# A change to a kernel

A Trainium2 kernel in raw Bass. Each change is traced through the code before it is run; then its result is given, and at the end why.

## The inputs

From the reference program:

~~~python
D_MODEL = 1024
BATCH = 1
SEQ = 256
DEPTH = 1
MEM_LEN = 256
GLA_HEADS = 4
GLA_DK = 64
GLA_DV = 128
GLA_RANK = 16
GLA_TAU = 16.0
GLA_CHUNK = 64
GLA_QK = GLA_HEADS * GLA_DK
GLA_V = GLA_HEADS * GLA_DV
FOX_HEADS = 4
FOX_HD = 128
FOX_W = FOX_HEADS * FOX_HD
FOX_BLOCK = 128
MEM_HEADS = 4
MEM_HD = 128
MEM_W = MEM_HEADS * MEM_HD
N_BRANCH = 3
BRANCH_W = 512
D_FF = -(-8 * D_MODEL // (3 * 256)) * 256
EPS = 1e-6
IN_SIZES = (GLA_QK, GLA_QK, GLA_V, GLA_V, GLA_RANK,
            FOX_W, FOX_W, FOX_W, FOX_HEADS,
            MEM_W,
            N_BRANCH * D_MODEL)
IN_WIDTH = sum(IN_SIZES)
IN_OFFSETS = tuple(int(o) for o in np.cumsum(IN_SIZES)[:-1])
DEPTH_2 = 2
N_MIXERS = 2
NORM_EPS = 1e-6
NEG = -1e30
D_FF_2 = 4 * D_MODEL
RET_HEADS = 4
RET_DK = D_MODEL // RET_HEADS
RET_DV = 2 * RET_DK
RET_CHUNK = 128
RET_THETA = 10000.0
RET_IN = 2 * RET_HEADS * RET_DK + 2 * RET_HEADS * RET_DV
MOBA_HEADS = 8
MOBA_DH = D_MODEL // MOBA_HEADS
MOBA_BLOCK = 256
def setup_inputs(seed=0):
    out = dict(first_inputs(seed))
    for name, value in second_inputs(seed + 1).items():
        if name != "x":
            out[name + "_2"] = value
    return out
def setup_inputs(seed=0):
    import zlib
    import numpy as np
    out = dict(_drawn_inputs(seed))
    spreads = {}
    factors = {'g_gla_out': 35.448,
     'b_fox_f': 26.056,
     'g_fox_q': 104.588,
     'g_fox_k': 107.333,
     'g_mem': 8.0,
     'g_mem_q': 8.0,
     'g_mem_k': 8.0,
     'ln_mlp_post_1_2': 21.488,
     'b_gla_a': 3.072,
     'g_ffn': 8.0,
     'ln_mix_post_0_2': 42.184,
     'ln_mlp_pre_0_2': 37.408,
     'ln_mlp_post_0_2': 40.816,
     'ln_mix_pre_1_2': 3.489,
     'ln_mix_post_1_2': 44.016,
     'ln_mix_pre_0_2': 4.31,
     'ln_mlp_pre_1_2': 8.0}
    for name, (base, spread) in spreads.items():
        noise = np.random.default_rng([zlib.crc32(name.encode()), seed]).standard_normal(out[name].shape)
        drawn = base * np.exp(spread * noise) if base else spread * noise
        out[name] = __import__('jax').numpy.asarray(drawn.astype(out[name].dtype))
    for name, factor in factors.items():
        out[name] = (out[name] * factor).astype(out[name].dtype)
    return out
~~~

## The kernel

This version passes the check below. Parts that the changes do not touch are left out, as marked.

~~~python
from contextlib import ExitStack
import numpy as np
import concourse.bass as bass
from concourse import mybir
F32 = mybir.dt.float32
F32R = mybir.dt.float32r
U32 = mybir.dt.uint32
EXP_AND_LN = 6
ALU = mybir.AluOpType
ACT = mybir.ActivationFunctionType
AX = mybir.AxisListType
P = 128
TOK = 256
D = 1024
DK = D // P
# ... lines 16 to 18 left out
FFN = 2816
FFK = FFN // P
MLP = 4096
MLPK = MLP // P
HD = 128
RING = 4
GK = 4
A_UNITS = ["mk", "mv", "mq", "gqk", "gv", "gg", "fq", "fk", "fv"]
BRANCHES = ["mem", "gla", "fox"]
GATES = [f"gate_{b}{n}" for n in range(2) for b in BRANCHES]
def plan():
    G, U, kts = {}, {}, []
    def unit(name, widths):
        U[name] = len(U)
        G[name] = len(kts)
# ... lines 34 to 43 left out
    for n in range(FFN // 256):
        unit(f"ffn{n}", [4, 4])
# ... lines 46 to 61 left out
    for n in range(2):
        unit(f"down1_{n}", [4] * 8)
    return G, U, kts
G, U, KTS = plan()
NG = len(KTS)
# ... lines 67 to 75 stand in the diff
    return drain
DRAIN = plan_drain()
TOGETHER = [("branch_gla1", "branch_fox1"), ("wout0", "wout1"), ("mobao0", "mobao1")]
def reads(name, t):
# ... lines 80 to 86 left out
BRANCH_ROW = {"gla": 0, "fox": 1, "mem": 2}
def plan_aux():
    plan, used = {}, [0] * 4
    def use(name, banks, first=0):
        for b, bank in enumerate(banks):
            used[bank] += 1
            plan[(name, first + b)] = (bank, used[bank])
# ... lines 94 to 115 left out
    use("fkT", [2, 3])
    use("gyT", [0, 1])
    use("fsc", [0, 1, 2, 3])
    use("fpT", [0, 1, 2, 3])
# ... lines 120 to 126 stand in the diff
    use("rqT1", [2, 3])
    use("rkT0", [0, 1])
    use("rkT1", [2, 3])
    use("rsc", [0, 1, 2, 3])
# ... lines 131 to 153 left out
NORMS = {key: n + 1 for n, key in enumerate(
# ... lines 155 to 173 left out
    at = 0
# ... lines 175 to 223 left out
def build(nc, wstream, x_in, mem_in, cpack, gpack, wsmall, w_a2, b_a, b_fox, b_gate, post, rett, mobat, dmask, out):
    ctx = ExitStack()
    with ctx:
        KB = 1024
        BASE = 16640
        def at(name, shape, kb, dt=F32):
            return nc.alloc_sbuf_tensor_at(name, shape, dt, offset=BASE + int(kb * KB))
        raw = at("raw", [P, RING, GK, C], 0)
        Wh = at("Wh", [P, RING, GK, C], 32, F32R)
        Wl = at("Wl", [P, RING, GK, C], 64, F32R)
        x = at("x", [P, 2, D], 96)
        xT = at("xT", [P, DK, 2, TOK], 104, F32R)
        xTh, xTl = xT[:, :, 0, :], xT[:, :, 1, :]
# ... lines 237 to 240 left out
        R = 131
# ... lines 242 to 262 left out
        wsm = at("wsm", [P, DK, 20], R + 40)
        wsmh = at("wsmh", [P, DK, 20], R + 40.75, F32R)
        wsml = at("wsml", [P, DK, 20], R + 41.5, F32R)
# ... lines 266 to 278 left out
        gexp = at("gexp", [P, 2, C], R + 68)
        go = at("go", [P, 2, C], R + 72)
        mrows = at("mrows", [P, 2, D], R + 52)
        sq = at("sq", [P, 2, C], 127)
        ffTh = at("ffTh", [P, FFK, TOK], R, F32R)
# ... lines 284 to 289 stand in the diff
        rqT = at("rqT", [P, 8, TOK], R + 16)
        rkT = at("rkT", [P, 8, TOK], R + 24)
        ryTh = at("ryTh", [P, 16, TOK], R + 16, F32R)
        RV = at("RV", [P, 4, 2, C], R + 32, F32R)
        RVl = at("RVl", [P, 4, 2, C], R + 48, F32R)
# ... lines 295 to 323 left out
        ps = [ctx.enter_context(nc.psum_tensor(f"ps{i}", [P, C], F32)) for i in range(4)]
        aux = [ctx.enter_context(nc.psum_tensor(f"aux{i}", [P, C], F32)) for i in range(4)]
        def K(name, a=0, b=None):
            o, w = CONST[name]
            return cst[:, o + a:o + (w if b is None else b)]
# ... lines 329 to 331 left out
        def S(name, a=0, b=None):
            o, w = SCAL[name]
            return sc[:, o + a:o + (w if b is None else b)]
        ident = K("ident")
        sems = {}
        def sem(name):
            if name not in sems:
                sems[name] = ctx.enter_context(nc.semaphore(name))
            return sems[name]
        landed = [sem(f"landed{i}") for i in range(RING)]
        hi_ready = sem("hi_ready")
        lo_ready = sem("lo_ready")
        gran_used = sem("gran_used")
        half_done = sem("half_done")
# ... lines 346 to 352 left out
        def wait_unit(eng, name, t):
            if t == 0:
                eng.wait_ge(half_done, U[name] + 1)
            else:
                eng.wait_ge(gran_used, GEND[name])
        def wait_drained(eng, name, t):
            eng.wait_ge(drained[DRAIN[name][0]], reads(name, t))
        def ss_count(p, n, t):
            return 2 * t + n + 1 if p == "p4" else 2 * n + t + 1
# ... lines 362 to 367 stand in the diff
            k, n = AUX[(name, b)]
            eng.wait_ge(aux_ready[k], n)
            return aux[k]
        def wait_read(eng, name, b=0):
            k, n = AUX[(name, b)]
            eng.wait_ge(aux_free[k], n)
        def free(ins, name, b=0):
            return ins.then_inc(aux_free[AUX[(name, b)][0]], 1)
        @block.sync
        def _(sp):
# ... lines 378 to 389 left out
            with sp.Fori(1, NG // RING) as i:
                for j in range(RING):
                    sp.wait_ge(lo_ready, i * RING + (j + 1 - RING))
                    sp.dma_start(raw[:, j, :, :], by_ring[i, j]).then_inc(landed[j], 16)
            for g in range(NG // RING * RING, NG):
                sp.wait_ge(lo_ready, g + 1 - RING)
# ... lines 396 to 402 left out
        def _(pool):
            def power(key, n):
                pool.wait_ge(sem("norm_var"), NORMS[key])
                nc.gpsimd.tensor_tensor(S(f"{key}_rstd", 0, n), S(f"{key}_var", 0, n),
                                        K("minus_half").broadcast_to([P, n]), ALU.pow).then_inc(sem("norm_rstd"), 1)
            def per_head(rows):
                return rows[:, :, :].rearrange("p t (h d) -> p (t h) d", d=HD)
            def times_head(rows, key):
                pool.wait_ge(sem("norm_rstd"), NORMS[key])
                v = per_head(rows)
                return nc.gpsimd.tensor_tensor(v, v, S(f"{key}_rstd").unsqueeze(2).broadcast_to([P, 8, HD]), ALU.mult)
            def head_norm(key, unit, rows, before):
                wait_drained(pool, unit, 1)
                if before:
                    pool.wait_ge(sem("norm_var"), NORMS[before])
                nc.gpsimd.tensor_tensor(sq[:, :, :], rows[:, :, :], rows[:, :, :], ALU.mult).then_inc(sem(f"{key}_sq"), 1)
# ... lines 419 to 433 left out
            for e in range(3):
                nc.gpsimd.tensor_tensor(gla_e[:, 1 + e, :, :], gla_e[:, 1 + e, :, :],
                                        GQK[:, :, 0:256] if e == 0 else GQK[:, :, 256:512],
                                        ALU.mult).then_inc(sem("gla_in"), 1)
# ... lines 438 to 445 left out
            nc.gpsimd.tensor_tensor(GG[:, :, :], GG[:, :, :], gexp[:, :, :], ALU.mult).then_inc(sem("gg_silu"), 1)
            pool.wait_ge(sem("fox_in"), 16)
            masks = K("tri_mask").unsqueeze(1).broadcast_to([P, 4, P])
            nc.gpsimd.tensor_tensor(fox_past[:, 0, :, :], fox_past[:, 1, :, :], masks, ALU.add).then_inc(sem("fox_table"), 1)
            nc.gpsimd.tensor_tensor(fox_past[:, 2, :, :], fox_past[:, 2, :, :], masks, ALU.add).then_inc(sem("fox_table"), 1)
            for t in range(2):
                wait_read(pool, "o", t)
            pool.wait_ge(sem("norm_var"), NORMS["mq"])
            nc.gpsimd.tensor_tensor(sq[:, :, :], go[:, :, :], go[:, :, :], ALU.mult).then_inc(sem("go_sq"), 1)
            power("go", 8)
            pool.wait_ge(sem("gg_silu"), 1)
            nc.gpsimd.tensor_tensor(GG[:, :, :], go[:, :, :], GG[:, :, :], ALU.mult).then_inc(sem("go_gated"), 1)
# ... lines 458 to 460 left out
            def bias(k):
                if k >= 2:
                    wait_drained(pool, GATES[k - 2], 1)
                c0 = BRANCH_ROW[BRANCHES[k % 3]] * D + k // 3 * C
                pool.dma_start(grow[:, (k % 2) * C:(k % 2 + 1) * C], b_gate[:, c0:c0 + C].broadcast_to([P, C]))\
                    .then_inc(sem(f"bias{k % 2}"), 16)
            wait_drained(pool, "fk", 1)
            pool.wait_ge(sem("norm_var"), NORMS["fq"])
            nc.gpsimd.tensor_tensor(sq[:, :, :], FK[:, :, :], FK[:, :, :], ALU.mult).then_inc(sem("fk_sq"), 1)
            pool.wait_ge(sem("norm_var"), NORMS["fk"])
            bias(0)
            bias(1)
            power("fk", 8)
            times_head(FK, "fk").then_inc(sem("fk_unit"), 1)
            for k in range(2, 6):
                bias(k)
            power("x1", 2)
            def swiglu(n, count):
                pool.wait_ge(sem("lsig_ready"), count + 2)
                gup = gu[:, n % 2, :, 0:256]
                nc.gpsimd.tensor_tensor(gup, gup, gu[:, n % 2, :, 256:512], ALU.mult).then_inc(sem("ff_prod"), 1)
# ... lines 482 to 491 stand in the diff
            pool.dma_start(rdm[:, :, :], dmask).then_inc(sem("rdm_in"), 16)
            for h in range(4):
                wait_drained(pool, f"ret{8 + h}", 1)
                pool.wait_ge(sem("rg_rec"), h + 1)
                nc.gpsimd.tensor_tensor(RG[:, h, :, :], RG[:, h, :, :], rge[:, :, :], ALU.mult).then_inc(sem("rg_silu"), 1)
# ... lines 497 to 499 left out
            pool.dma_start(grow[:, :], post[0:1, :].broadcast_to([P, D])).then_inc(sem("post_in"), 16)
            def after_mix(p, xk, nxt):
                for t in range(2):
                    pool.wait_ge(sem(f"{p}_var"), t + 1)
                    nc.gpsimd.tensor_tensor(S(f"{p}_rstd", t, t + 1), S(f"{p}_var", t, t + 1),
                                            K("minus_half"), ALU.pow).then_inc(sem(f"{p}_rstd"), 1)
                if nxt is not None:
                    pool.wait_ge(drained["dve"], nxt[1])
                    pool.dma_start(grow[:, :], post[nxt[0]:nxt[0] + 1, :].broadcast_to([P, D])).then_inc(sem("post_in"), 16)
                    if xk == "x4":
                        power(xk, 2)
            def squares(m):
                def one(n):
                    pool.wait_ge(drained["act"], 2 * n + (DRAIN[f"up{m}_0"][1] + 2))
                    h = hrow[:, n, :, :]
                    nc.gpsimd.tensor_tensor(h, h, h, ALU.mult).then_inc(sem(f"h{m}_rows"), 1)
# ... lines 516 to 520 left out
            pool.wait_ge(gran_used, G["moba0"])
# ... lines 522 to 525 left out
            def rope(k, unit, rows, key):
# ... lines 527 to 530 left out
                for m, (half, f) in enumerate(((0, cos), (1, sin), (1, cos), (0, sin))):
                    nc.gpsimd.tensor_tensor(btmp[:, m, :, :, :], halves[half], f, ALU.mult).then_inc(sem("rope_part"), 1)
                pool.wait_ge(sem("rope_part"), 4 * k + 4)
                nc.gpsimd.tensor_tensor(halves[0], btmp[:, 0, :, :, :], btmp[:, 1, :, :, :], ALU.subtract).then_inc(sem("rope_half"), 1)
                nc.gpsimd.tensor_tensor(halves[1], btmp[:, 2, :, :, :], btmp[:, 3, :, :, :], ALU.add).then_inc(sem(key), 1)
# ... lines 536 to 544 left out
        def _(pe):
# ... lines 546 to 563 left out
            def bank_read(name):
                def wait(t):
                    if U[name] >= 2:
                        wait_drained(pe, UNITS[U[name] - 2], t)
# ... lines 568 to 571 left out
            def product(name, operand, before=None, leave=0, bank_free=None):
                th, tl = operand
                for g in range(G[name], GEND[name] - leave):
                    if before and g - G[name] in before:
                        before[g - G[name]]()
                    granule(g % RING, g + 1, th, tl, kts_of(name, g), U[name] % 2, g == G[name], g == GEND[name] - 1,
                            bank_free or bank_read(name))
            def tile_by_tile(steps, before, steps0=None, ready=None):
                assert len(steps) <= RING
                for t in range(2):
                    for k, (name, g, (th, tl)) in enumerate(steps0 if steps0 and t == 0 else steps):
                        if (t, k) in before:
                            before[(t, k)]()
                        if t == 0:
                            pe.wait_ge(lo_ready, g + 1)
                        if g == G[name]:
                            bank_read(name)(t)
                        mm = half_granule(g % RING, th, tl, kts_of(name, g), U[name] % 2, t, g == G[name], g == GEND[name] - 1,
                                          ready if t == 0 and name == steps[0][0] else None)
                        if t == 1:
                            mm.then_inc(gran_used, 1)
                        elif g == GEND[name] - 1:
                            mm.then_inc(half_done, 1)
            def steps_of(names, operand, last=RING):
                all_of = [(n, g, operand) for n in names for g in range(G[n], GEND[n])]
                return all_of[-last:]
            def open_aux(name, b=0):
                k, n = AUX[(name, b)]
                if n > 1:
                    pe.wait_ge(aux_free[k], n - 1)
                return aux[k]
            def done(ins, name, b=0):
                ins.then_inc(aux_ready[AUX[(name, b)][0]], 1)
            def turn(name, b, blocks):
                o = open_aux(name, b)
                for at, src in blocks:
                    tr = nc.tensor.transpose(o[0:src.shape[1], at:at + P], src, ident)
                done(tr, name, b)
# ... lines 610 to 612 left out
            def turn_tile(name, rows, ready, t):
                for b in range(2):
                    ready(t, b)
                    turn(name, 2 * t + b, [(j * P, rows[:, t, (4 * b + j) * P:(4 * b + j + 1) * P]) for j in range(4)])
            def next_tile(name, rows, ready, t):
# ... lines 618 to 626 stand in the diff
                    wait_read(pe, name, b)
            def keep_warm(count):
                for _ in range(count):
                    nc.tensor.matmul(bank("mv", 0), warm[:, 0:P], warm[:, :], start=True, stop=True)
            def first_unit():
                for g in range(2):
                    for half in range(2):
                        if half == 0:
                            pe.wait_ge(sem("lo_half"), g + 1)
                        else:
                            pe.wait_ge(lo_ready, g + 1)
                        wait_operand("memT", (2 * g + half,))
                        for j in (2 * half, 2 * half + 1):
                            for t in range(2):
                                for q, (a, w) in enumerate(((memTh, Wh), (memTh, Wl), (memTl, Wh))):
                                    mm = nc.tensor.matmul(bank("mk", t), a[:, 4 * g + j, t * P:(t + 1) * P], w[:, g, j, :],
                                                          start=(g == 0 and j == 0 and q == 0), stop=(g == 1 and j == 3 and q == 2))
                                if g == 1 and j == 3 and t == 0:
                                    mm.then_inc(half_done, 1)
                    mm.then_inc(gran_used, 1)
# ... lines 647 to 661 left out
            def narrow():
# ... lines 663 to 666 left out
                for k in range(DK):
                    nc.tensor.matmul(o[0:20, :], wsmh[:, k, :], xT[:, k, :, :], start=(k == 0), stop=False, skip_group_check=True)
                    mm = nc.tensor.matmul(o[0:20, 0:TOK], wsml[:, k, :], xTh[:, k, :], start=False, stop=(k == DK - 1),
                                          skip_group_check=True)
# ... lines 671 to 696 left out
                mm = nc.tensor.matmul(o[:, 4:8], K("ones"), S("lf", 0, 4), start=False, stop=True, skip_group_check=True)
# ... lines 698 to 757 left out
            for c in (1, 2, 3):
                t, half = c // 2, c % 2
                i0 = t * P + 64 * half
                for pr in range(2):
                    at0 = (2 * t + pr) * P
                    for odd in range(2):
                        r = 64 * odd
                        mm = nc.tensor.matmul(of[odd][64 * half:64 * half + 64, at0:at0 + P], gqT[r:r + 64, pr, i0:i0 + 64],
                                              state[r:r + 64, c - 1, pr, :], start=False, stop=(half == 1),
                                              skip_group_check=True)
# ... lines 768 to 838 left out
            def added(name):
                return lambda t, b: wait_drained(pe, name, t)
            tile_by_tile([("branch_gla1", G["branch_gla1"], yT["gla"]), ("branch_fox1", G["branch_fox1"], yT["fox"])],
                         {(1, 1): next_tile("mgT", merged, merged_ready, 0)})
            tile_by_tile(steps_of(["wout0", "wout1"], (xTh, xTl)),
                         {(0, 0): half_ready("mgT", 0), (0, 1): half_ready("mgT", 1),
                          (0, 2): next_tile("mgT", merged, merged_ready, 1),
                          (1, 0): half_ready("mgT", 2), (1, 1): half_ready("mgT", 3), (1, 2): next_tile("x1T", x, added("wout1"), 0)})
            def ff_unit(n, i=None, between=None):
                name = f"ffn{n}"
                def read_out(t):
                    d = reads(f"ffn{n}", t) - 4
                    pe.wait_ge(drained["act"], d if i is None else i * 4 + d)
                for q in range(2):
                    g = G[name] + q
                    if q and between:
                        between()
                    granule(g % RING, g + 1 if i is None else i * 4 + (g + 1), xTh, xTl, range(4 * q, 4 * q + 4),
                            U[name] % 2, q == 0, q == 1, read_out)
            def ff_turned(n, i=None):
                pe.wait_ge(sem("ff_h"), n + 1 if i is None else i * 2 + (n + 1))
                k, use = AUX[(f"ffT{n}", 0)]
                pe.wait_ge(aux_free[k], use - 1 if i is None else i + (use - 1))
                for kk in range(2):
                    for t in range(2):
# ... lines 864 to 885 stand in the diff
            def turn_rot(name, rows, key, j):
                pe.wait_ge(sem(key), j + 1)
                for b in range(2):
                    turn(f"{name}{j}", b, [(kk * TOK + t * P, rows[:, t, j * C + (2 * b + kk) * P:j * C + (2 * b + kk + 1) * P])
                                           for kk in range(2) for t in range(2)])
            turn_rot("rqT", RQ, "rq_rot", 0)
            product("ret3", (xTh, xTl))
            turn_rot("rqT", RQ, "rq_rot", 1)
            product("ret4", (xTh, xTl))
            turn_rot("rkT", RK, "rk_rot", 0)
            product("ret5", (xTh, xTl))
            turn_rot("rkT", RK, "rk_rot", 1)
            product("ret6", (xTh, xTl))
# ... lines 899 to 901 left out
            for h in range(4):
                o = open_aux("rsc", h)
# ... lines 904 to 907 left out
                done(mm, "rsc", h)
            product("ret7", (xTh, xTl))
# ... lines 910 to 942 left out
            def mlp(m, xname, after):
                begin([f"up{m}_0", f"up{m}_1"], f"{xname}T", x, rows_ready(xname))
                def up(n, i):
                    name = f"up{m}_{n}"
                    for c in range(4):
# ... lines 948 to 952 left out
                        for kt in range(DK):
# ... lines 954 to 957 left out
                            nc.tensor.matmul(o[:, :], Wh[:, g % RING, kt % 4, w], xT[:, kt, :, :], start=(kt == 0), stop=False,
                                             skip_group_check=True)
# ... lines 960 to 981 left out
                def before(q):
                    def go_on():
                        if q < 2:
                            wait_operand(f"h{m}T{q}", range(2))
                        else:
                            pe.wait_ge(sem("h_low"), 6 * m + q - 1)
                    return go_on
# ... lines 989 to 1033 left out
        def _(act):
# ... lines 1035 to 1041 left out
                nc.scalar.activation(rows, rows, ACT.Ln, bias=1.0).then_inc(sem("log_ready"), 1)
            def sigmoid(rows, count, signal):
                act.wait_ge(sem("lsig_ready"), count)
                nc.scalar.activation(rows, rows, ACT.Exp).then_inc(signal, 1)
            def split(g, i=None):
                if g >= NG:
                    return
                slot, nk = g % RING, KTS[g]
                land, used = 16 * (g // RING + 1), g + 1 - RING
                act.wait_ge(landed[slot], land if i is None else i * 16 + land)
                if g >= RING:
                    act.wait_ge(gran_used, used if i is None else i * RING + used)
                nc.scalar.activation(Wh[:, slot, 0:nk, :], raw[:, slot, 0:nk, :], ACT.Copy).then_inc(hi_ready, 1)
# ... lines 1055 to 1062 left out
            def rows(name, dst, key):
                def go():
                    act.wait_ge(sem("norm_rstd"), NORMS[key])
                    for t in range(2):
                        wait_unit(act, name, t)
                        nc.scalar.activation(dst(t), bank(name, t), ACT.Copy,
                                             scale=S(f"{key}_rstd", t, t + 1)).then_inc(drained["act"], 1)
                return go
            def high(name, b, dst, kts, gain=None):
# ... lines 1072 to 1076 left out
                for j, kt in enumerate(kts):
                    nc.scalar.activation(dst[:, kt, :], o[:, j * TOK:(j + 1) * TOK], ACT.Copy,
                                         scale=gcol(gain, kt)).then_inc(sem(f"{name}_hi"), 1)
            def high_tile(name, t, dst, gain=None):
                for b in (2 * t, 2 * t + 1):
# ... lines 1082 to 1087 left out
                    for j in range(4):
                        nc.scalar.activation(dst[:, k0 + j, t * P:(t + 1) * P], o[:, j * P:(j + 1) * P], ACT.Copy,
                                             scale=gcol(gain, k0 + j)).then_inc(sem(f"{name}_hi"), 1)
# ... lines 1091 to 1112 left out
            def split_half(g, half):
# ... lines 1114 to 1117 left out
                ks = slice(2 * half, 2 * half + 2)
# ... lines 1119 to 1177 left out
            def gg_rows():
                act.wait_ge(sem("norm_rstd"), NORMS["x0"])
                for t in range(2):
                    wait_unit(act, "gg", t)
                    nc.scalar.activation(gexp[:, t, :], bank("gg", t), ACT.Abs, scale=S("x0_rstd", t, t + 1))
                    nc.scalar.activation(GG[:, t, :], bank("gg", t), ACT.Copy,
                                         scale=S("x0_rstd", t, t + 1)).then_inc(drained["act"], 1)
# ... lines 1185 to 1270 left out
            wait_drained(act, "wout1", 1)
            square_sums("x1", x, junk[:, :])
            def ff(n, i=None):
                name = f"ffn{n}"
                split(G[name] + RING, i)
                count = n if i is None else i * 2 + n
                if n >= 2 or i is not None:
                    act.wait_ge(sem("ff_h"), count - 1)
                for t in range(2):
                    if t == 0:
                        act.wait_ge(half_done, count + (U["ffn0"] + 1))
                    else:
                        act.wait_ge(gran_used, GEND[name] if i is None else i * RING + GEND[name])
                    o = bank(name, t)
                    nc.scalar.activation(fe[:, n % 2, t, :], o[:, 0:256], ACT.Abs,
                                         scale=S("x1_rstd", t, t + 1)).then_inc(sem("ff_abs"), 1)
                    nc.scalar.activation(gu[:, n % 2, t, :], o[:, :], ACT.Copy,
                                         scale=S("x1_rstd", t, t + 1)).then_inc(drained["act"], 1)
                act.wait_ge(sem("ff_abs"), count * 2 + 2)
                nc.scalar.activation(fe[:, n % 2, :, :], fe[:, n % 2, :, :], ACT.Exp, scale=-1.0).then_inc(sem("ff_exp"), 1)
                act.wait_ge(sem("ff_exp"), count + 1)
                nc.scalar.activation(fe[:, n % 2, :, :], fe[:, n % 2, :, :], ACT.Ln, bias=1.0).then_inc(sem("log_ready"), 1)
                split(GEND[name] - 1 + RING, i)
                act.wait_ge(sem("lsig_ready"), count + 2)
                nc.scalar.activation(fe[:, n % 2, :, :], fe[:, n % 2, :, :], ACT.Exp).then_inc(sem("ff_rec"), 1)
            def ff_high(n, i=None):
                k, use = AUX[(f"ffT{n}", 0)]
                act.wait_ge(aux_ready[k], use if i is None else i + use)
                dst = ffTh[:, :, :].rearrange("p (n k) t -> p n k t", k=2)
# ... lines 1300 to 1318 stand in the diff
            wait_drained(act, "ffd1", 1)
            square_sums("x2", x, junk2[:, :])
            for j in range(2):
                unit(f"ret{j}", rows(f"ret{j}", lambda t: RQ[:, t, j * C:(j + 1) * C], "x2"))
            unit("ret2", rows("ret2", lambda t: RK[:, t, 0:C], "x2"))
            def rq_turned(j):
                for b in range(2):
                    o = wait_aux(act, f"rqT{j}", b)
                    nc.scalar.activation(rqT[:, 4 * j + 2 * b:4 * j + 2 * b + 2, :], o[:, :], ACT.Copy)\
# ... lines 1328 to 1331 left out
            def rv_high(h):
                def go():
                    act.wait_ge(sem("norm_rstd"), NORMS["x2"])
                    for t in range(2):
                        wait_unit(act, f"ret{4 + h}", t)
                        nc.scalar.activation(RV[:, h, t, :], bank(f"ret{4 + h}", t), ACT.Copy,
                                             scale=S("x2_rstd", t, t + 1)).then_inc(sem("rv_hi"), 1)
# ... lines 1339 to 1341 left out
            for h in range(4):
                wait_read(act, "rsc", h)
                nc.scalar.activation(rscT[:, h, :], rdm[:, h, :], ACT.Copy).then_inc(sem("rsc_hi"), 1)
            unit("ret7", rv_high(3))
            def gate_rows(h):
                def go():
# ... lines 1348 to 1350 left out
                    for t in range(2):
# ... lines 1352 to 1354 left out
                        nc.scalar.activation(RG[:, h, t, :], o[:, :], ACT.Copy,
                                             scale=S("x2_rstd", t, t + 1)).then_inc(drained["act"], 1)
# ... lines 1357 to 1368 left out
            act.wait_ge(sem("norm_rstd"), NORMS["x2"])
# ... lines 1370 to 1394 left out
            def down_squares(p, name, n, tiles=(0, 1)):
                for t in tiles:
                    scale = D ** -0.5
                    if p in SQUARED:
                        act.wait_ge(sem("norm_rstd"), NORMS[SQUARED[p]])
                        scale = S(f"{SQUARED[p]}_invs", t, t + 1)
                    wait_unit(act, name, t)
                    square(junk[:, 0:C], bank(name, t), S(f"{p}_ss", 2 * t + n, 2 * t + n + 1), sem(f"{p}_ss"), ss_count(p, n, t),
                           scale=scale)
# ... lines 1404 to 1406 left out
            def mlp(m, xname, p, after, gain):
# ... lines 1408 to 1420 left out
                def h_high(n):
                    dst = hTh[:, :, :].rearrange("p (n b k) t -> p n b k t", b=2, k=2)
# ... lines 1423 to 1425 left out
                def rows_high(n, i):
# ... lines 1427 to 1430 left out
                    dst = hTh[:, :, :].rearrange("p (n k) t -> p n (k t)", k=4)
# ... lines 1432 to 1468 left out
            def bq_turned(j):
                for b in range(2):
                    o = wait_aux(act, f"bqT{j}", b)
                    free(nc.scalar.activation(bqT[:, 4 * j + 2 * b:4 * j + 2 * b + 2, :], o[:, :], ACT.Copy,
                                              scale=float(HD) ** -0.5), f"bqT{j}", b)
# ... lines 1474 to 1512 left out
        def _(dve):
# ... lines 1514 to 1518 left out
            def split(g, i=None):
                if g >= NG:
                    return
                slot, nk = g % RING, KTS[g]
                dve.wait_ge(hi_ready, g + 1 if i is None else i * RING + (g + 1))
                nc.vector.tensor_tensor(Wl[:, slot, 0:nk, :], raw[:, slot, 0:nk, :], Wh[:, slot, 0:nk, :].bitcast(F32),
                                        ALU.subtract).then_inc(lo_ready, 1)
# ... lines 1526 to 1548 left out
            def f32(t):
                return t[:, :, :].bitcast(F32)
# ... lines 1551 to 1585 left out
            def log_sigmoid(rows, z, count):
                dve.wait_ge(sem("log_ready"), count)
                nc.vector.scalar_tensor_tensor(out=rows, in0=z, scalar=0.0, in1=rows, op0=ALU.min, op1=ALU.subtract)\
                    .then_inc(sem("lsig_ready"), 1)
# ... lines 1590 to 1598 left out
            def split_half(g, half):
# ... lines 1600 to 1603 left out
                ks = slice(2 * half, 2 * half + 2)
# ... lines 1605 to 1629 left out
                dve.wait_ge(sem("norm_rstd"), NORMS["x0"])
# ... lines 1631 to 1718 left out
            def branch_rows(b, n):
                def go(tiles=(0, 1)):
                    dve.wait_ge(sem("gate_rec"), 3 * n + BRANCHES.index(b) + 1)
                    for t in tiles:
                        wait_unit(dve, f"branch_{b}{n}", t)
                        m = merged[:, t, n * C:(n + 1) * C]
                        dst = m if b == "mem" else gate[b][:, t, :]
# ... lines 1726 to 1769 left out
            def fox_probs():
                for h in (1, 3):
                    o = wait_aux(dve, "fpT", h)
                    nc.vector.tensor_copy(fpT[:, h, 0, :], o[:, 0:TOK])
                    free(nc.vector.tensor_copy(fpT[:, h, 1, P:TOK], o[:, TOK + P:2 * TOK]), "fpT", h)
# ... lines 1775 to 1787 left out
            low_tile("mgT", 0, xTl, xTh)
# ... lines 1789 to 1791 left out
            low_tile("mgT", 1, xTl, xTh)
            def add_rows(name, n):
                def go(tiles=(0, 1)):
                    for t in tiles:
                        wait_unit(dve, name, t)
                        v = x[:, t, n * C:(n + 1) * C]
                        nc.vector.tensor_tensor(v, bank(name, t), v, ALU.add).then_inc(drained["dve"], 1)
                return go
            def mixed(t):
# ... lines 1801 to 1810 stand in the diff
                k, use = AUX[(f"ffT{n}", 0)]
                count = n if i is None else i * 2 + n
                dve.wait_ge(sem("ffT_hi"), count + 1)
                lo = ffTl[:, :, :].rearrange("p (n k) t -> p n k t", k=2)
# ... lines 1815 to 1833 stand in the diff
                split(g + RING)
            cross(GEND["ffd1"], "x2T", "pre0", lambda t: add_rows("ffd1", 1)((t,)))
            x_stats("x2")
            dve.wait_ge(sem("rtab_in"), 16)
            def rotate(rows, j, key):
                def go():
                    wait_drained(dve, f"ret{j + (2 if key == 'rk_rot' else 0)}", 1)
                    xs = rows[:, :, j * C:(j + 1) * C].rearrange("p t (h c) -> p t h c", c=256)
                    ts = rtmp[:, :, :].rearrange("p t (h c) -> p t h c", c=256)
                    sn = rtab[:, :, 1, :].unsqueeze(2).broadcast_to([P, 2, 2, 256])
                    cs = rtab[:, :, 0, :].unsqueeze(2).broadcast_to([P, 2, 2, 256])
                    for t in range(2):
                        nc.vector.tensor_tensor(ts[:, t, :, 0::2], xs[:, t, :, 1::2], sn[:, t, :, 0::2], ALU.mult)
                        i = nc.vector.tensor_tensor(ts[:, t, :, 1::2], xs[:, t, :, 0::2], sn[:, t, :, 1::2], ALU.mult)
                    link(i)
                    link(nc.vector.tensor_tensor(xs, xs, cs, ALU.mult))
                    nc.vector.tensor_tensor(xs, xs, ts, ALU.add).then_inc(sem(key), 1)
# ... lines 1851 to 1859 left out
            def rv_low(h):
                def go():
                    for t in range(2):
                        dve.wait_ge(sem("rv_hi"), 2 * h + t + 1)
                        nc.vector.scalar_tensor_tensor(out=RVl[:, h, t, :], in0=bank(f"ret{4 + h}", t), scalar=S("x2_rstd", t, t + 1),
                                                       in1=RV[:, h, t, :].bitcast(F32), op0=ALU.mult,
                                                       op1=ALU.subtract).then_inc(drained["dve"], 1)
# ... lines 1867 to 1881 left out
            def ry_rows(h):
                dve.wait_ge(sem("rg_silu"), h + 1)
                for t in range(2):
                    nc.vector.scalar_tensor_tensor(out=RO[:, t, h, :], in0=RO[:, t, h, :],
                                                   scalar=S("ro_rstd", 2 * h + t, 2 * h + t + 1), in1=RG[:, h, t, :],
                                                   op0=ALU.mult, op1=ALU.mult).then_inc(sem("ry_rows"), 1)
            def ry_low(h):
                for b in range(2):
                    k, _ = AUX[(f"ryT{h}", b)]
                    dve.wait_ge(sem("ryT_hi"), 2 * h + b + 1)
                    kt = 4 * h + 2 * b
# ... lines 1893 to 1900 left out
            dve.wait_ge(sem("norm_rstd"), NORMS["ro"])
# ... lines 1902 to 1911 left out
            def gained(p, name, n, k):
                def go(tiles=(0, 1)):
                    dve.wait_ge(sem("post_in"), 16 * k)
                    for t in tiles:
                        dve.wait_ge(sem(f"{p}_ss"), ss_count(p, n, t))
                        dst, gain = ygs(p)[:, t, n * C:(n + 1) * C], grow[:, n * C:(n + 1) * C]
# ... lines 1918 to 1948 left out
            def mlp(m, xname, p, after, gain, post_k):
# ... lines 1950 to 1954 left out
                def h_low(n):
                    lo = hTl[:, :, :].rearrange("p (n b k) t -> p n b k t", b=2, k=2)
                    hi = f32(hTh).rearrange("p (n b k) t -> p n b k t", b=2, k=2)
# ... lines 1958 to 1962 left out
                def rows_low(n, i):
                    dve.wait_ge(sem(f"h{m}T_hi"), i * 2 + (n + 3))
                    lo = hTl[:, :, :].rearrange("p (n k) t -> p n (k t)", k=4)
                    hi = f32(hTh).rearrange("p (n k) t -> p n (k t)", k=4)
# ... lines 1967 to 1972 left out
                                            ALU.mult).then_inc(sem("norm_rstd"), 1)
# ... lines 1974 to 2032 left out
            def moba_probs(h):
                pr = bprob if h < 4 else bprob2
                dve.wait_ge(sem("b_exp"), 2 * h + 2)
                ks = (2 * h, 2 * h + 2)
# ... lines 2037 to 2075 left out
    I = {k: np.asarray(v) for k, v in inputs.items()}
# ... lines 2077 to 2086 left out
    for n, c0 in IN_COLS.items():
# ... lines 2088 to 2100 left out
    for n, c0 in enumerate(MOBA_COLS):
# ... lines 2102 to 2125 left out
~~~

## The check

Each version is built for the chip and then run in the instruction-level simulator with its race detector on. The run must end, and the outputs must be finite and agree with the reference within bounds. A version can fail by a data race, a semaphore race, a deadlock, NaN or inf, wrong values, a read of memory that it has not written, or a refusal by the build. The simulator fills memory that was never written with NaN and refuses most reads of bytes that still belong to an earlier tile. The race detector takes semaphore waits and drains, with what follows from them, as order. Queue order serves between TensorE's matmuls and transposes, except in the row-tile case below; on another engine it does not order a compute instruction's write after an earlier compute instruction's read, whatever the distance. It also counts as data races, when nothing orders them, two engines on one PSUM bank and 32-partition quadrant, reads included; two matmuls from different row tiles of one tiling mode into one bank and quadrant; and two Pool instructions in which different Q7 cores both read or both write the same 16 partitions, the cores being counted from each operand's start partition. A wait on an engine's compute instruction covers its earlier compute instructions. Most reads of SBUF or PSUM bytes last written under another tensor's name are refused, padding included.

## Change 1, to the kernel above

~~~diff
--- before.py
+++ after.py
@@ -67,9 +67,13 @@
 UNITS = list(U)
 GEND = {n: (G[UNITS[k + 1]] if k + 1 < len(UNITS) else NG) for k, n in enumerate(UNITS)}
 RET_V = [f"ret{n}" for n in range(4, 8)]
+FF_ROWS = 3
+FF_COLS = [f"ffn{n}" for n in range(FF_ROWS, FFN // 256)]
 def plan_drain():
     drain, count = {}, {"act": 0, "dve": 0}
     for n in UNITS:
+        if n in FF_COLS:
+            continue
         by = "dve" if n.startswith(("gate", "branch", "wout", "ffd", "reto", "down", "mobao")) or n in RET_V else "act"
         drain[n] = (by, count[by])
         count[by] += 2
@@ -120,7 +124,8 @@
     use("foT", [0, 1, 2, 3])
     use("mgT", [0, 1, 2, 3])
     use("x1T", [0, 1, 2, 3])
-    for n in range(FFN // 256):
+    use("x1r", [3])
+    for n in range(FF_ROWS):
         use(f"ffT{n}", [n % 2])
     use("x2T", [0, 1, 2, 3])
     use("rqT0", [0, 1])
@@ -284,6 +289,11 @@
         ffTl = at("ffTl", [P, FFK, TOK], R + 22, F32R)
         gu = at("gu", [P, 2, 2, C], R + 44)
         fe = at("fe", [P, 2, 2, 256], R + 52)
+        guc = at("guc", [P, 2, 4, TOK], R + 44)
+        xn = at("xn", [P, 2, DK, TOK], R + 56, F32R)
+        xs = at("xs", [P, DK, TOK], R + 64)
+        fpart = at("fpart", [P, 4, TOK], R + 72)
+        dg = at("dg", [P, 2, P], R + 72)
         RQ = at("RQ", [P, 2, D], R)
         RK = at("RK", [P, 2, D], R + 8)
         RO = at("RO", [P, 2, 4, C], R)
@@ -362,6 +372,8 @@
         SQUARED = {"p3": "x3", "p5": "x5"}
         def column_bank(m, c):
             return ps[(2 * U[f"up{m}_0"] + c) % 4]
+        def ff_bank(c):
+            return ps[(2 * U[FF_COLS[0]] + c) % 4]
         def bank(name, t):
             return ps[2 * (U[name] % 2) + t][:, :]
         def wait_aux(eng, name, b=0):
@@ -482,10 +494,20 @@
                 pool.wait_ge(sem("ff_prod"), count + 1)
                 pool.wait_ge(sem("ff_rec"), count + 1)
                 nc.gpsimd.tensor_tensor(gup, gup, fe[:, n % 2, :, :], ALU.mult).then_inc(sem("ff_h"), 1)
-            swiglu(0, 0)
-            with pool.Fori(0, 5) as i:
-                for n in (1, 2):
-                    swiglu(n, i * 2 + n)
+            def swiglu_columns(n, i):
+                count = i * 2 + n
+                pool.wait_ge(sem("lsig_ready"), count + 2)
+                pool.wait_ge(sem("ff_read"), i * 8 + 4 * (n - FF_ROWS + 1))
+                gup = guc[:, n % 2, 0:2, :]
+                nc.gpsimd.tensor_tensor(gup, gup, guc[:, n % 2, 2:4, :], ALU.mult).then_inc(sem("ff_prod"), 1)
+                pool.wait_ge(sem("ff_prod"), count + 1)
+                pool.wait_ge(sem("ff_rec"), count + 1)
+                nc.gpsimd.tensor_tensor(gup, gup, fe[:, n % 2, :, :], ALU.mult).then_inc(sem("ff_h"), 1)
+            for n in range(FF_ROWS):
+                swiglu(n, n)
+            with pool.Fori(0, 4) as i:
+                for n in (3, 4):
+                    swiglu_columns(n, i)
             power("x2", 2)
             pool.wait_ge(gran_used, G["ret0"])
             pool.dma_start(rtab[:, :, :, :], rett).then_inc(sem("rtab_in"), 16)
@@ -618,9 +640,9 @@
                 return lambda: turn_tile(name, rows, ready, t)
             def half_ready(name, b):
                 return lambda: wait_operand(name, (b,))
-            def begin(names, name, rows, ready):
+            def begin(names, name, rows, ready, also=()):
                 tile_by_tile(steps_of(names, (xTh, xTl)),
-                             {(0, 0): half_ready(name, 0), (0, 1): half_ready(name, 1), (0, 2): next_tile(name, rows, ready, 1),
+                             {**dict(also), (0, 0): half_ready(name, 0), (0, 1): half_ready(name, 1), (0, 2): next_tile(name, rows, ready, 1),
                               (1, 0): half_ready(name, 2), (1, 1): half_ready(name, 3)})
             def wait_operand(name, banks):
                 for b in banks:
@@ -864,22 +886,55 @@
                         tr = nc.tensor.transpose(aux[k][:, kk * TOK + t * P:kk * TOK + (t + 1) * P],
                                                  gu[:, n % 2, t, kk * P:(kk + 1) * P], ident)
                 tr.then_inc(aux_ready[k], 1)
-            begin(["ffn0", "ffn1"], "x1T", x, added("wout1"))
+            def spread_x1():
+                pe.wait_ge(sem("x1_diag"), 1)
+                o = open_aux("x1r")
+                for t in range(2):
+                    mm = nc.tensor.matmul(o[:, t * P:(t + 1) * P], K("ones"), dg[:, t, :], start=True, stop=True)
+                done(mm, "x1r")
+            def ff_columns(n, i):
+                name = f"ffn{n}"
+                for c in range(4):
+                    if isinstance(i, int) and n == FF_ROWS:
+                        wait_drained(pe, f"ffn{n - 2 + c // 2}", c % 2)
+                    else:
+                        pe.wait_ge(sem("ff_read"), i * 8 + (4 * (n - FF_ROWS) + c - 3))
+                    o = ff_bank(c)
+                    w = slice(c * P, (c + 1) * P)
+                    for kt in range(DK):
+                        g = G[name] + kt // 4
+                        if c == 0 and kt % 4 == 0:
+                            pe.wait_ge(lo_ready, i * 4 + (g + 1))
+                        nc.tensor.matmul(o[:, :], Wh[:, g % RING, kt % 4, w], xn[:, :, kt, :], start=(kt == 0), stop=False,
+                                         skip_group_check=True)
+                        mm = nc.tensor.matmul(o[:, 0:TOK], Wl[:, g % RING, kt % 4, w], xn[:, 0, kt, :], start=False,
+                                              stop=(kt == DK - 1), skip_group_check=True)
+                        if c == 3 and kt % 4 == 3:
+                            mm.then_inc(gran_used, 1)
+                        elif kt == DK - 1:
+                            mm.then_inc(half_done if c == 1 else sem("ff_done"), 1)
+            begin(["ffn0", "ffn1"], "x1T", x, added("wout1"), {(1, 2): spread_x1})
             ff_unit(2, None, lambda: ff_turned(0))
             ff_turned(1)
-            with pe.Fori(1, 5) as i:
-                for n in (1, 2):
-                    ff_unit(n, i)
-                    ff_turned(n - 1, i)
+            pe.wait_ge(sem("xn_low"), 2)
+            ff_columns(3, 0)
+            ff_turned(2)
+            ff_columns(4, 0)
+            with pe.Fori(1, 4) as i:
+                ff_columns(3, i)
+                ff_columns(4, i)
             def ff_ready(q):
                 def go_on():
-                    if q == 3:
-                        ff_turned(10)
                     for n in range(2 * q, min(2 * q + 2, FFN // 256)):
-                        wait_operand(f"ffT{n}", (0,))
+                        if n < FF_ROWS:
+                            wait_operand(f"ffT{n}", (0,))
+                        else:
+                            pe.wait_ge(sem("ff_low"), n - FF_ROWS + 1)
                 return go_on
-            product("ffd0", (ffTh, ffTl), before={q: ff_ready(q) for q in range(6)})
-            product("ffd1", (ffTh, ffTl), leave=RING)
+            def ff_free(c0):
+                return lambda t: pe.wait_ge(sem("ff_read"), 4 * len(FF_COLS) - 4 + c0 + t + 1)
+            product("ffd0", (ffTh, ffTl), before={q: ff_ready(q) for q in range(6)}, bank_free=ff_free(0))
+            product("ffd1", (ffTh, ffTl), leave=RING, bank_free=ff_free(2))
             tile_by_tile(steps_of(["ffd1"], (ffTh, ffTl)), {(1, 1): next_tile("x2T", x, added("ffd1"), 0)})
             begin(["ret0", "ret1"], "x2T", x, added("ffd1"))
             product("ret2", (xTh, xTl))
@@ -1300,19 +1355,55 @@
                 nc.scalar.activation(dst[:, n if i is None else i * 2 + n, :, :], aux[k][:, :], ACT.Copy)\
                     .then_inc(sem("ffT_hi"), 1)
             act.wait_ge(sem("norm_rstd"), NORMS["x1"])
+            def xn_high():
+                for half in range(2):
+                    act.wait_ge(sem("xn_rows"), half + 1)
+                    ks = slice(4 * half, 4 * half + 4)
+                    nc.scalar.activation(xn[:, 0, ks, :], xs[:, ks, :], ACT.Copy).then_inc(sem("xn_high"), 1)
+            def low_part(n, i, c):
+                k = n - FF_ROWS
+                if c == 1:
+                    act.wait_ge(half_done, i * 2 + (U[f"ffn{n}"] + 1))
+                elif c < 3:
+                    act.wait_ge(sem("ff_done"), i * 4 + (2 * k + c // 2 + 1))
+                else:
+                    act.wait_ge(gran_used, i * RING + GEND[f"ffn{n}"])
+                nc.scalar.activation(fpart[:, c, :], ff_bank(c)[:, TOK:2 * TOK], ACT.Copy).then_inc(sem("ff_part"), 1)
+            def ff_columns(n, i, late=None):
+                name, count, e = f"ffn{n}", i * 2 + n, fe[:, n % 2, :, :]
+                low_part(n, i, 0)
+                low_part(n, i, 1)
+                act.wait_ge(sem("ff_h"), count - 1)
+                act.wait_ge(sem("ff_read"), i * 8 + (4 * (n - FF_ROWS) + 2))
+                nc.scalar.activation(e, guc[:, n % 2, 0:2, :], ACT.Abs).then_inc(sem("ff_abs"), 2)
+                act.wait_ge(sem("ff_abs"), count * 2 + 2)
+                nc.scalar.activation(e, e, ACT.Exp, scale=-1.0).then_inc(sem("ff_exp"), 1)
+                act.wait_ge(sem("ff_exp"), count + 1)
+                nc.scalar.activation(e, e, ACT.Ln, bias=1.0).then_inc(sem("log_ready"), 1)
+                low_part(n, i, 2)
+                act.wait_ge(sem("lsig_ready"), count + 2)
+                nc.scalar.activation(e, e, ACT.Exp).then_inc(sem("ff_rec"), 1)
+                low_part(n, i, 3)
+                split(G[name] + RING, i)
+                split(GEND[name] - 1 + RING, i)
+                if late:
+                    late()
+                act.wait_ge(sem("ff_h"), count + 1)
+                dst = ffTh[:, :, :].rearrange("p (n k) t -> p n k t", k=2)
+                nc.scalar.activation(dst[:, count, :, :], guc[:, n % 2, 0:2, :], ACT.Copy).then_inc(sem("ffT_hi"), 1)
             ff(0)
+            xn_high()
             ff(1)
             ff_high(0)
             ff(2)
             ff_high(1)
-            with act.Fori(1, 5) as i:
-                for n in (1, 2):
-                    ff(n, i)
-                    ff_high(n - 1, i)
+            ff_columns(3, 0, lambda: ff_high(2))
+            ff_columns(4, 0)
+            with act.Fori(1, 4) as i:
+                ff_columns(3, i)
+                ff_columns(4, i)
             for g in range(G["ffd0"], GEND["ffd0"]):
                 split(g + RING)
-                if g == G["ffd0"] + 2:
-                    ff_high(10)
             for g in range(G["ffd1"], GEND["ffd1"] - RING):
                 split(g + RING)
             cross(GEND["ffd1"], "x2T", "pre0")
@@ -1801,10 +1892,30 @@
                 for n in range(2):
                     add_rows(f"wout{n}", n)((t,))
             cross(GEND["wout1"], "x1T", "g_ffn", mixed)
+            nc.vector.tensor_tensor(xs[:, :, :], f32(xTh), f32(xTl), ALU.add).then_inc(sem("xn_sum"), 1)
             x_stats("x1")
+            dve.wait_ge(sem("norm_rstd"), NORMS["x1"])
+            for t in range(2):
+                i = nc.vector.tensor_scalar(dg[:, t, :], ident, S("x1_rstd", t, t + 1), None, ALU.mult)
+            i.then_inc(sem("x1_diag"), 1)
+            def xn_rows():
+                o = wait_aux(dve, "x1r")
+                dve.wait_ge(sem("xn_sum"), 1)
+                for half in range(2):
+                    ks = slice(4 * half, 4 * half + 4)
+                    r = o[:, 0:TOK].unsqueeze(1).broadcast_to([P, 4, TOK])
+                    nc.vector.tensor_tensor(xs[:, ks, :], xs[:, ks, :], r, ALU.mult).then_inc(sem("xn_rows"), 1)
+            def xn_low():
+                for half in range(2):
+                    dve.wait_ge(sem("xn_high"), half + 1)
+                    ks = slice(4 * half, 4 * half + 4)
+                    nc.vector.tensor_tensor(xn[:, 1, ks, :], xs[:, ks, :], xn[:, 0, ks, :].bitcast(F32), ALU.subtract)\
+                        .then_inc(sem("xn_low"), 1)
             def ff(n, i=None):
                 name = f"ffn{n}"
                 split(G[name] + RING, i)
+                if n == 0:
+                    xn_rows()
                 log_sigmoid(fe[:, n % 2, :, :], gu[:, n % 2, :, 0:256], n + 2 if i is None else i * 2 + (n + 2))
                 split(GEND[name] - 1 + RING, i)
             def ff_low(n, i=None):
@@ -1815,19 +1926,45 @@
                 hi = f32(ffTh).rearrange("p (n k) t -> p n k t", k=2)
                 nc.vector.tensor_tensor(lo[:, count, :, :], per_kt(aux[k], 2), hi[:, count, :, :], ALU.subtract)\
                     .then_inc(aux_free[k], 1)
+            def add_part(n, i, c):
+                dve.wait_ge(sem("ff_part"), i * 8 + (4 * (n - FF_ROWS) + c + 1))
+                nc.vector.tensor_tensor(guc[:, n % 2, c, :], ff_bank(c)[:, 0:TOK], fpart[:, c, :], ALU.add)\
+                    .then_inc(sem("ff_read"), 1)
+            def columns_low(n, i):
+                count = i * 2 + n
+                dve.wait_ge(sem("ffT_hi"), count + 1)
+                lo = ffTl[:, :, :].rearrange("p (n k) t -> p n k t", k=2)
+                hi = f32(ffTh).rearrange("p (n k) t -> p n k t", k=2)
+                nc.vector.tensor_tensor(lo[:, count, :, :], guc[:, n % 2, 0:2, :], hi[:, count, :, :], ALU.subtract)\
+                    .then_inc(sem("ff_low"), 1)
+            def ff_columns(n, i, before=None, late=None):
+                name = f"ffn{n}"
+                add_part(n, i, 0)
+                add_part(n, i, 1)
+                if before:
+                    before()
+                log_sigmoid(fe[:, n % 2, :, :], guc[:, n % 2, 0:2, :], i * 2 + (n + 2))
+                add_part(n, i, 2)
+                add_part(n, i, 3)
+                split(G[name] + RING, i)
+                split(GEND[name] - 1 + RING, i)
+                if late:
+                    late()
             ff(0)
+            xn_low()
             ff(1)
             ff_low(0)
             ff(2)
             ff_low(1)
-            with dve.Fori(1, 5) as i:
-                for n in (1, 2):
-                    ff(n, i)
-                    ff_low(n - 1, i)
+            ff_columns(3, 0, None, lambda: ff_low(2))
+            ff_columns(4, 0, lambda: columns_low(3, 0))
+            with dve.Fori(1, 4) as i:
+                ff_columns(3, i, lambda: columns_low(2, i))
+                ff_columns(4, i, lambda: columns_low(3, i))
             for g in range(G["ffd0"], GEND["ffd0"] - 1):
                 split(g + RING)
-                if g == G["ffd0"] + 2:
-                    ff_low(10)
+                if g == G["ffd0"]:
+                    columns_low(4, 3)
             add_rows("ffd0", 0)()
             split(GEND["ffd0"] - 1 + RING)
             for g in range(G["ffd1"], GEND["ffd1"] - RING):
~~~

### Trace

1. Hunks in order.
- `plan_drain`: `FF_ROWS = 3`; ffn3 to ffn10 leave DRAIN.
- `plan_aux`: adds `use("x1r", [3])`; ffT shrinks to three uses, on banks 0, 1, 0.
- SBUF: guc (over gu), xn, xs, fpart, dg.
- `ff_bank`.
- Pool: three `swiglu`, then a loop of `swiglu_columns`.
- `begin(also=)`.
- PE: `spread_x1`, `ff_columns`, new `ff_ready` and `ff_free`.
- Act: `xn_high`, `low_part`, `ff_columns`.
- DVE: the xs sum, dg, `xn_rows`, `xn_low`, `add_part`, `columns_low`, `ff_columns`.

2. Unit coverage. FFN // 256 = 11. Rows take 0, 1, 2; columns take i*2+n for i = 0..3, n = 3, 4, which is 3..10. Every engine peels i=0 or loops from 0, so eight column units match everywhere.

3. DRAIN without ffn3..10. Who still asks for them? ffd0 and ffd1 would through `bank_read`, but both now pass `bank_free`. ret0 looks back two units to ffd0, which is present. `ff_columns(3, 0)` on PE asks for ffn1 (c=0,1) and ffn2 (c=2,3). Parity: ffn3 shares ffn1's bank pair, and c=2,3 falls on the other pair, ffn2's. Act increments drained twice for each of ffn0..2, so the shifted counts hold.

4. PE signals. For c=0 and c=2, kt=7 increments ff_done; c=1 increments half_done; c=3 increments gran_used at kt=3 and kt=7. Per unit: 2, 1, 2. Act waits: k=0, c=0 gives ff_done 1 and c=2 gives 2; k=1 gives 3 and 4; i=3, k=1 gives 12+3=15 and 16, of 16 in all. half_done i*2+U+1 and gran_used i*4+GEND fit one and two per unit. Closed.

5. PSUM reuse. PE at unit k column c waits ff_read ≥ 4k+c-3 (plus 8i). The previous unit's column c produces 4(k-1)+c+1, the same number. i=1, n=3, c=0 gives 5, the fifth add. DVE reads the bank only after ff_part, so Act and DVE are ordered on it, and ff_read follows both reads. For ffd0, `ff_free(0)` waits 29 and 30, for ffd1 31 and 32; banks 0,1 then 2,3 relative to ffn3, since U of ffn3 and ffd0 differ by eight. Good.

6. Shared bytes. xn is R+56 to R+72 and xs is R+64 to R+72, exactly xn[:,1]. `xn_low` half h writes where it reads, after `xn_high` ≥ h+1 says Act has finished that half. Half 1 of xs is untouched by half 0. dg is the first 1 KiB of fpart; fpart column 0 is written after ff_done 1, long after PE's `spread_x1` read dg. Top end R+76 equals that of go, so no growth.

7. guc over gu. ffn3 writes slot 1 after PE's c=0 matmul, which follows `ff_turned(1)`. ffn4 writes slot 0 after `ff_turned(2)`. Later, does add_part for unit n race `columns_low` of n-2? Act reaches its low part for n only after ff_h of n-1, which needs all four ff_read of n-1; adds 2 and 3 come after `columns_low(n-2)` on DVE. Ordered.

8. Pool. `swiglu_columns` needs lsig_ready count+2 and four more ff_read; for i=3, n=4 that is 32. ff_prod and ff_h stay one per unit. Act's Abs adds 2 to ff_abs in one go, so count*2+2 is reached.

9. Arithmetic of the spread. ones^T times diag(rstd) puts rstd[j] in column j on all partitions, both operands F32. The xs sum reads xTl, last written by DVE inside `cross`; whether a wait stands between is in left-out lines, so this stays open as a possible race.

10. Aux bank 3 accounting. `use("x1r", [3])` raises used[3] by one. Say x1T bank 3 has count m; x1r has m+1; x2T bank 3 has m+2, as ffT touches only banks 0 and 1. `spread_x1` calls `open_aux("x1r")`, waiting aux_free[3] ≥ m, supplied by x1T's reader. `done` gives aux_ready[3] = m+1, and DVE's `wait_aux(dve, "x1r")` passes.

11. Who increments aux_free[3] for x1r? `xn_rows` is its only reader: both tensor_tensors end in `.then_inc(sem("xn_rows"), 1)`, with no `free(..., "x1r")`. Act's `xn_high` and DVE's `xn_low` signal xn_high and xn_low. `spread_x1` only does `done`. The name is new, so no unchanged line frees it by name; `ff_low` increments aux_free[k] for banks 0 and 1 only. Thus aux_free[3] stays at m.

12. Consequence. x2T is turned by `turn_tile`: for tile t, b=0,1 gives `turn(name, 2*t + b, ...)`. Tile 0 uses banks 0 and 1, whose counts match. Tile 1, run as (0,2) in `begin(["ret0","ret1"], "x2T", ...)`, reaches `turn("x2T", 3, ...)`, whose `open_aux` waits aux_free[3] ≥ (m+2)-1 = m+1. The next increment of that semaphore could come only from the reader of x2T bank 3 itself, which waits for this transpose. PE stops there; Act and DVE wait on x2T, and everything after starves.

13. Could anything stall earlier? `spread_x1` at (1,2) waits x1_diag, which needs both tiles added and transposed, work PE did at (0,2) and before. Act's ff(0) needs gran_used at t=1, and `xn_high` comes after; DVE's `xn_rows` precedes the log step Act needs, and waits for PE's x1r and DVE's own earlier xn_sum. `ff_ready` for q=1 waits ff_low 1, q=5 waits ff_low 8; eight `columns_low` run (3 through 10), the last by `columns_low(4, 3)`. No earlier stop.

14. Weighing. The missing release of aux bank 3 is certain on every schedule, from printed lines alone. The open possibility is the same-engine read of xTl in step 9. The forecast is a hang: PE waits for ever on aux_free[3] at the fourth x2T transpose.

Verdict before the run: it deadlocks (chance of passing: 4 in 100).

### Result

The version failed with a data race.

~~~text
RaceCondition: Single-core race (core 0)
READ(xT_53) without proper synchronization with prior op WRITE(xT_53) which is DVE instruction #222, but this READ is only synchronized with DVE instructions through #220.
Prior Instruction I-8164 : DVE TensorScalarPtr wait:S[x1T_hi]>=12 out=[dt.float32r@xT_53_set+384:[[4096, 128], [1, 128]]] in=[dt.float32@aux2_set:[[512, 128], [1, 128]], dt.float32@gains_55_set+16:[[64, 128], [1, 1]], dt.float32@xT_53_set+128:[[4096, 128], [1, 128]]] op0=AluOpType.mult reverse0=False op1=AluOpType.subtract reverse1=False apply_transpose=False is_tensor_scalar_addr=False is_scalar_tensor_tensor=True is_tensor_tensor_scan=False negate_second_output=False 
Current Instruction I-8173 : DVE TensorTensor out=[dt.float32@xs_109_set:[[2048, 128], [1, 2048]]] in=[dt.float32@xT_53_set:[[4096, 128], [512, 8], [1, 256]], dt.float32@xT_53_set+256:[[4096, 128], [512, 8], [1, 256]]] op=AluOpType.add  update:S[xn_sum]++1
~~~

## Trying a fix

Step 9 left this open. The read is I-8173, the sum that fills xs and raises xn_sum. The write is I-8164, DVE instruction #222, which waits x1T_hi >= 12 and writes xTl, k tile 0, token tile 1 (offset 384 = 256 + 128). The read is ordered only through #220. The added sum follows `cross` without a wait on those writes, and DVE queue order does not count. A repair must wait for all x1T low writes. `wait_read` on x1T's four banks names their release, the signal PE takes through `wait_operand`, so the early sum can stay in place. Steps 10 to 12 also hold: x1r is never freed. The second multiply of `xn_rows` must free it, and Act then takes that release for half 1.

~~~diff
--- before.py
+++ after.py
@@ -1358,5 +1358,8 @@
             def xn_high():
                 for half in range(2):
-                    act.wait_ge(sem("xn_rows"), half + 1)
+                    if half == 0:
+                        act.wait_ge(sem("xn_rows"), 1)
+                    else:
+                        wait_read(act, "x1r")
                     ks = slice(4 * half, 4 * half + 4)
                     nc.scalar.activation(xn[:, 0, ks, :], xs[:, ks, :], ACT.Copy).then_inc(sem("xn_high"), 1)
@@ -1893,4 +1896,6 @@
                     add_rows(f"wout{n}", n)((t,))
             cross(GEND["wout1"], "x1T", "g_ffn", mixed)
+            for b in range(4):
+                wait_read(dve, "x1T", b)
             nc.vector.tensor_tensor(xs[:, :, :], f32(xTh), f32(xTl), ALU.add).then_inc(sem("xn_sum"), 1)
             x_stats("x1")
@@ -1905,5 +1910,9 @@
                     ks = slice(4 * half, 4 * half + 4)
                     r = o[:, 0:TOK].unsqueeze(1).broadcast_to([P, 4, TOK])
-                    nc.vector.tensor_tensor(xs[:, ks, :], xs[:, ks, :], r, ALU.mult).then_inc(sem("xn_rows"), 1)
+                    scaled = nc.vector.tensor_tensor(xs[:, ks, :], xs[:, ks, :], r, ALU.mult)
+                    if half == 0:
+                        scaled.then_inc(sem("xn_rows"), 1)
+                    else:
+                        free(scaled, "x1r")
             def xn_low():
                 for half in range(2):
~~~

The sum now starts after the releases that follow the low writes, all earlier in DVE's queue, so no new cycle arises. Freeing x1r supplies the count m+1 that x2T's fourth transpose awaits, and orders Act's half 1 after the second multiply. The PSUM and guc counts recounted closed. What remains is that xs, xn or dg may lie over a tensor in left-out lines, such as the scratch of square_sums. Success is more likely than not. Chance of passing: 77 in 100.

The patched version passed the check.

The race is gone and the whole check passes, though the patched version was not run on a chip. The patch cures the fault and keeps the change whole. That their release marks them complete is likely, a guess at left-out lines; whether bank 3's wait alone would do was not tried. The missing x1r release never showed as a hang, so no run tested that hunk alone.

## Why change 1 failed

The race detector sets the rule: a DVE read of bytes that an earlier DVE instruction wrote needs a semaphore wait or a drain that covers the write, and queue order is neither. Before the change, no printed DVE line after `cross` read xTl; PE, its reader in the next products, waits through `wait_operand`.

On the chip the case is unclear. The Trainium skill's VectorE page says the DRAIN makes no same-engine read-after-write safe and measured stale tails, but one intervening DVE op removed them. Here the low parts of later kt likely lie between, and the last-written columns are read at the end of a 2048-element stream. Not run.

The trace in hindsight. Step 9 reached the place: it said the sum "reads xTl, last written by DVE inside `cross`", then left it "open as a possible race". Step 14 ranked it below the hang because the hang was certain. The printed code favoured the race: the change adds the read directly after `cross` with no new wait, and the DVE line that followed there before is `x_stats("x1")`, so nothing shown had needed a wait on these writes. The sum also comes long before the x2T transposes, so it is met first.

Steps 10 to 12 describe a real second defect by the printed lines. The race stopped the run, so the hang never showed. The patched version lacks the defect, since `free(scaled, "x1r")` supplies the count.

To carry over. When a change adds a DVE instruction that reads what earlier DVE instructions wrote, look for a semaphore wait or a drain that covers the last of those writes, and rank its absence by where the read is issued, ahead of any later hang.
